# A change to a kernel

A Trainium2 kernel in raw Bass. Each change is traced through the code before it is run; then its result is given, and at the end why.

## The inputs

From the reference program:

~~~python
D_MODEL = 1024
BATCH = 1
SEQ = 512
DEPTH = 2
CHUNK = 64
Q_BLOCK = 128
EPS = 1e-6
D_PLE = 256
D_FF = 2816
A_HEADS = 8
A_KV_HEADS = 2
A_HEAD_DIM = 64
A_WINDOW = 128
A_WINDOW_CHUNKS = A_WINDOW // CHUNK
S5_CH = 256
S5_GROUP = 16
S5_GROUPS = S5_CH // S5_GROUP
S5_STATE = 64
C_HEADS = 8
C_HEAD_DIM = 64
C_Q_RANK = 256
C_KV_RANK = 128
IDX_HEADS = 4
IDX_DIM = 64
TOPK_MAX = 256
D_HEADS = 4
D_HEAD_DIM = 64
EV_WIDTHS = (A_HEADS * A_HEAD_DIM, A_KV_HEADS * A_HEAD_DIM, A_KV_HEADS * A_HEAD_DIM, S5_CH)
EV_IN = A_HEADS * A_HEAD_DIM + 2 * A_KV_HEADS * A_HEAD_DIM + S5_CH
EV_OUT = A_HEADS * A_HEAD_DIM + S5_CH
OD_WIDTHS = (C_Q_RANK, C_KV_RANK, IDX_DIM, IDX_HEADS,
             2 * D_HEADS * D_HEAD_DIM, 2 * D_HEADS * D_HEAD_DIM, 2 * D_HEADS * D_HEAD_DIM)
OD_IN = C_Q_RANK + C_KV_RANK + IDX_DIM + IDX_HEADS + 6 * D_HEADS * D_HEAD_DIM
OD_OUT = C_HEADS * C_HEAD_DIM + 2 * D_HEADS * D_HEAD_DIM
kernel_name = 'hybrid_streaming_encoder'
~~~

The reference program's inputs, by name, type and shape:

~~~text
x: float32 [1, 512, 1024]
p: float32 [2, 1, 512, 256]
norms: float32 [2, 4, 1024]
ffn_w_gate: float32 [2, 2, 1024, 2816]
ffn_w_up: float32 [2, 2, 1024, 2816]
ffn_w_down: float32 [2, 2, 2816, 1024]
ple_w_gate: float32 [2, 1024, 1024]
ple_w_proj: float32 [2, 256, 1024]
ev_w_in: float32 [1, 1024, 1024]
ev_w_out: float32 [1, 768, 1024]
a_sinks: float32 [1, 8]
s5_lam_re: float32 [1, 16, 64]
s5_lam_im: float32 [1, 16, 64]
s5_log_dt: float32 [1, 16]
s5_b_re: float32 [1, 16, 64, 16]
s5_b_im: float32 [1, 16, 64, 16]
s5_c_re: float32 [1, 16, 16, 64]
s5_c_im: float32 [1, 16, 16, 64]
s5_d: float32 [1, 16, 16]
s5_w_glu: float32 [1, 256, 256]
od_w_in: float32 [1, 1024, 1988]
od_w_out: float32 [1, 1024, 1024]
c_q_norm: float32 [1, 256]
c_kv_norm: float32 [1, 128]
c_w_uq: float32 [1, 256, 512]
c_w_uk: float32 [1, 128, 8, 64]
c_w_uv: float32 [1, 128, 8, 64]
c_w_qidx: float32 [1, 256, 256]
d_lam_q1: float32 [1, 64]
d_lam_k1: float32 [1, 64]
d_lam_q2: float32 [1, 64]
d_lam_k2: float32 [1, 64]
d_head_norm: float32 [1, 128]
final_norm: float32 [1024]
~~~

## The kernel

This version passes the check below. Parts that the changes do not touch are left out, as marked.

~~~python
from contextlib import ExitStack
import math
import concourse.bass as bass
from concourse import mybir
F32 = mybir.dt.float32
F32R = mybir.dt.float32r
I32 = mybir.dt.int32
ACT = mybir.ActivationFunctionType
ALU = mybir.AluOpType
AX_X = mybir.AxisListType.X
MULT, ADD, SUB = ALU.mult, ALU.add, ALU.subtract
P = 128
D = 1024
T = 512
FF = 2816
KD = D // P
NF = FF // P
# ... lines 18 to 25 left out
HD = 64
# ... lines 27 to 39 left out
FFN_UP, FFN_DOWN = 2 * NF, NF
PLAINS = (6, 4, 6, 4)
PLAIN_BANKS = ((0, 1), (2, 3), (5, 6), (0, 1), (2, 3), (0, 1))
SQUARED = (2, 6)
FAST_BEFORE = tuple(sum(NF - p for p in PLAINS[:f]) for f in range(4))
# ... lines 45 to 50 left out
STARTS = tuple(sum(LENGTHS[:i]) for i in range(len(LENGTHS) + 1))
# ... lines 52 to 56 left out
CHOOSING = tuple(m for m in range(NQ) if (m + 1) * QB > KEEP)
# ... lines 58 to 60 left out
D_UNITS = 4 * NQ
# ... lines 62 to 70 left out
SELECTS = {4: 1, 6: 1, 7: 5, 8: 5, 9: 4, 10: 4, 11: 4, 12: 3, 13: 4, 14: 1}
# ... lines 72 to 95 left out
def encoder(nc, A, out):
    with ExitStack() as ctx:
# ... lines 98 to 105 left out
        act_hi, at_hi = sb("act_hi", [P, NF * T], F32R)
        act_lo, at_lo = sb("act_lo", [P, NF * T], F32R)
# ... lines 108 to 127 left out
        def over(name, shape, where, dt=F32):
            return nc.alloc_sbuf_tensor_at(name, shape, dt, offset=where)
        free_hi, free_lo = at_hi + 8 * tile_bytes, at_lo + 8 * tile_bytes
# ... lines 131 to 135 left out
        prob = [over(f"prob{i}", [P, HEADS, P], a)
                for i, a in enumerate((free_lo + 24576, at_hi + 8192))]
# ... lines 138 to 142 left out
        sc_re = over("sc_re", [P, S5_J, S5_C], at_hi + 6 * tile_bytes)
        sc_im = over("sc_im", [P, S5_J, S5_C], at_hi + 7 * tile_bytes)
# ... lines 145 to 154 left out
        c_re = over("c_re", [P, S5_J, S5_P, S5_L], at_hi)
        c_im = over("c_im", [P, S5_J, S5_P, S5_L], at_hi + 4096)
        w_re = over("w_re", [P, S5_J, P], at_hi + 8192)
# ... lines 158 to 189 left out
        guess = over("guess", [P, 2, T], at_hi)
        guess_sq = over("guess_sq", [P, 2, T], at_hi + 2 * tile_bytes)
# ... lines 192 to 197 left out
                for m, a in zip(CHOOSING, (free_lo + 18432, free_lo + 16384, free_lo + 14336))]
        lam_vec = over("lam_vec", [P, 4, HD], free_lo + 19456)
        work = over("work", [P, T], free_lo + 20480)
        rank = over("rank", [P, T], free_lo + 22528)
        pt = over("pt", [P, 2, T], free_lo + 24576)
        relu = over("relu", [P, IDX, T], at_lo)
        lam_prod = over("lam_prod", [P, 2, HD], at_lo + 4 * tile_bytes)
        o_d = over("o_d", [P, 4, T], at_hi + 4 * tile_bytes)
        unused = over("unused", [P, 4, T], at_lo + 4 * tile_bytes)
        q_t = over("q_t", [P, 4, T], at_x)
        k_t = over("k_t", [P, 4, T], at_x + 8192)
        v_h = over("v_h", [P, 4, T], at_x_lo)
        sm = [over(f"sm{i}", [P, T], a) for i, a in enumerate(
            (at_t1, at_t1 + 2048, at_t2, at_t2 + 2048, at_square, at_square + 2048))]
# ... lines 212 to 217 stand in the diff
        xs_hi = over("xs_hi", [P, 4, KH, HALF], at_hi + 6 * tile_bytes, F32R)
        xs_lo = over("xs_lo", [P, 4, KH, HALF], at_hi + 14 * tile_bytes, F32R)
        corner_hi = over("corner_hi", [P, KH, HALF], at_hi + 2 * tile_bytes, F32R)
        corner_lo = over("corner_lo", [P, KH, HALF], at_hi + 4 * tile_bytes, F32R)
        part_sum = over("part_sum", [P, 4, T], at_x)
        p_raw = over("p_raw", [P, PLE_K, T], at_hi)
        p_hi = over("p_hi", [P, PLE_K, T], at_hi + 2 * tile_bytes, F32R)
        p_lo = over("p_lo", [P, PLE_K, T], at_hi + 4 * tile_bytes, F32R)
        result = over("result", [P, KD, T], free_lo)
        first_sq = over("first_sq", [P, KD, T], free_lo)
        ps = ctx.enter_context(nc.psum_tensor("ps", [P, 8, T], F32))
        scratch_u = nc.dram_tensor("scratch_u", [S5_G * S5_P, S5_L, S5_C], F32).ap()
        scratch_y = nc.dram_tensor("scratch_y", [S5_G * S5_P, S5_L, S5_C], F32).ap()
        raw_loaded = [sem(f"raw_loaded{i}") for i in range(SLOTS)]
# ... lines 232 to 248 left out
        corrected = sem("corrected")
        corrections = [0]
        tile_done = sem("tile_done")
        z_ready = sem("z_ready")
        p_loaded = sem("p_loaded")
        p_hi_ready = sem("p_hi_ready")
        p_ready = sem("p_ready")
        ple_scaled = sem("ple_scaled")
        ple_gate = sem("ple_gate")
        ple_term = sem("ple_term")
        x_free = sem("x_free")
        stored = sem("stored")
        out_ready = sem("out_ready")
        end = {n: sem(f"end_{n}") for n in ("square", "sums", "std", "rstd", "diag", "spread",
                                            "copied", "gained", "out")}
# ... lines 264 to 269 stand in the diff
        tab_act = sem("tab_act")
        tab_pe = sem("tab_pe")
        tab_taps = sem("tab_taps")
        tab_zero = sem("tab_zero")
        tab_c = sem("tab_c")
        tab_moved = sem("tab_moved")
        tab_in = sem("tab_in")
        glu_loaded = sem("glu_loaded")
        pads_ready = sem("pads_ready")
        u_moved = sem("u_moved")
        u_sorted = sem("u_sorted")
        y_moved = sem("y_moved")
        s5 = {n: sem(f"s5_{n}") for n in ("x_done", "step", "state_ready", "y_done", "y_copied",
                                          "skip_done", "gelu_done", "glu_done", "gate_ready",
                                          "prod_done", "hi_ready", "lo_ready")}
# ... lines 285 to 297 left out
        def turn_of(first, j, i=0):
            return i + (first + j) // SLOTS
        def split_hi(act, first, j, i=0):
# ... lines 301 to 307 left out
        def split_lo(dve, first, j, i=0):
            if isinstance(i, int) and first + 4 * i + j >= CHUNKS:
                return
            slot = slot_of(first, j)
            dve.wait_ge(hi_ready, i * 4 + (first + j + 1))
            dve.tensor_tensor(w_lo[:, slot], raw[:, slot], w_hi[:, slot].bitcast(F32), SUB)\
               .then_inc(split_ready, 1)
        def counted(each, f, i, b, n):
            return i * (2 * each) + (each * (b - PLAINS[f] + FAST_BEFORE[f]) + n)
        def halves_of(first, b):
            turn = 2 * (first % SLOTS)
            t2 = (turn + 4) % (2 * SLOTS)
            t4 = t2 + 1 + b % 2
            return {"own": slice(turn, turn + 2), "B11": turn, "B21": turn + 1,
                    "T13": slice((turn + 2), (turn + 4)), "T1": turn + 2, "T3": turn + 3,
                    "T24": slice(t2, t4 + 1, t4 - t2), "T2": t2, "T4": t4,
# ... lines 324 to 329 stand in the diff
        def z_base(n):
            return 0 if n == 1 else EV_IN
        def tiles_before(n, k):
            return KD * (n - 1) + k + 1
        AFTER = 8
        POOL_OUT = 2
        def sums_before(n):
            return sum(KD - 1 if m == 0 else 2 * KD - 1 - GROUP * (m in SQUARED) for m in range(n))
        def squares_before(n):
            return KD + GROUP * SQUARED.index(n)
        def gained_lo(dve, n, k):
            dve.wait_ge(x_hi_ready, KD * n + k + 1)
            if n == 0:
                dve.wait_ge(h_loaded[k // 2], 16)
            dve.scalar_tensor_tensor(out=x_lo[:, k], in0=h[:, k], scalar=gains[:, n, k:k + 1],
                                     in1=x_hi[:, k].bitcast(F32), op0=MULT, op1=SUB)\
               .then_inc(x_lo_ready, 1)
        def corrected_root(dve, i, dst, mean):
# ... lines 348 to 352 left out
            return dve.scalar_tensor_tensor(out=dst[:], in0=guess_sq[:, i], scalar=1.5,
# ... lines 354 to 358 left out
        def act_low(dve, f, t):
            dve.wait_ge(ffn_sems["act_hi_ready"], t + 1 + NF * f)
# ... lines 361 to 363 left out
        def tiles_split(j):
            return range(2 if j == 0 else 4 + 2 * j, min(6 + 2 * j, NF))
        def ffn_up_dve(dve, f, n, first):
            s = ffn_sems
            plain = PLAINS[f]
            pair = plain // 2
            def gate(t):
# ... lines 371 to 373 left out
            def up(t):
                dve.wait_ge(chunk_used, first + 2 * t + 2)
                dve.tensor_tensor(t2[:, t % 2], ps[:, PLAIN_BANKS[t][1]], rstd[:], MULT)\
                   .then_inc(s["up_scaled"], 1)
            def plain_product(t):
                dve.wait_ge(s["up_scaled"], t + 1 + NF * f)
                dve.wait_ge(s["silu_done"], t + 1 + NF * f)
                dve.tensor_tensor(act_f[:, t * T:(t + 1) * T], t2[:, t % 2], t1[:, t % 2], MULT)\
                   .then_inc(s["prod_done"], 1)
            def normalised(pair):
                rows = slice(2 * pair, 2 * pair + 2)
                dve.wait_ge(fast["x_gained"], KD * f + 2 * pair + 2)
                dve.tensor_tensor(xn[:, rows], xn[:, rows],
                                  rstd[:].unsqueeze(1).to_broadcast([P, 2, T]), MULT)\
                   .then_inc(fast["x_normed"], 1)
            def weight_sums(i, b):
                slot = slot_of(first, 2 * b)
# ... lines 391 to 408 stand in the diff
                   .then_inc(fast["t_ready"], 1)
            def own_lo(i, b, which):
                slot = slot_of(first, 2 * b)
                at = halves_of(first, b)[("own", "B22")[which]]
                src = raw_half[:, 2 * slot:2 * slot + 2] if which == 0 else raw_half[:, 2 * slot + 3]
                dve.wait_ge(hi_ready, i * 4 + (first + 2 * b + which + 1))
                dve.tensor_tensor(wf_lo[:, at], src, wf_hi[:, at].bitcast(F32), SUB)\
                   .then_inc(split_ready, 1)
            def gate_left(i, b):
                dve.wait_ge(fast["product"], counted(5, f, i, b, 4))
                dve.wait_ge(fast["copied"], counted(4, f, i, b, 1))
                dve.tensor_tensor(t1[:, b % 2, 0:HALF], ps[:, banks_of(b)[1], 0:HALF],
                                  part_sum[:, 0, HALF:], ADD).then_inc(s["gate_scaled"], 1)
            def up_right(i, b):
                dve.wait_ge(fast["copied"], counted(4, f, i, b, 4))
# ... lines 424 to 429 left out
            def product(i, b):
                dve.wait_ge(s["up_scaled"], i * 2 + (b + 1) + NF * f)
                dve.wait_ge(s["silu_done"], i * 2 + (b + 1) + NF * f)
                dve.scalar_tensor_tensor(out=act_f[:, bass.ds((i * 2 + b) * T, T)],
# ... lines 434 to 452 left out
            def residual_lo(o):
                dve.wait_ge(fast["x_hi"], 7 * f + o + 1)
                if o < 4:
                    dst, src, hi = xs_lo[:, o], x_sum[:, o], xs_hi[:, o]
                elif o == 4:
                    dst, src, hi = corner_lo[:], quarter(xn, o), corner_hi[:]
                else:
                    dst, src, hi = (quarter(a, o) for a in (x_lo, xn, x_hi))
                dve.tensor_tensor(dst, src, hi.bitcast(F32), SUB).then_inc(fast["x_ready"], 1)
            def opening_tile():
                weight_sums(pair, 1)
                gate_left(pair, 0)
                own_lo(pair, 1, 0)
                sums_lo(pair, 1, 1)
                up_right(pair, 0)
                sums_lo(pair, 1, 0)
                own_lo(pair, 1, 1)
# ... lines 470 to 475 stand in the diff
                own_lo(i, b + 1, 0)
                up_right(i, b)
                sums_lo(i, b + 1, 1)
                own_lo(i, b + 1, 1)
                up_left(i, b)
                product(i, b)
            def last_tile(i, b):
                act_low(dve, f, 0)
                act_low(dve, f, 1)
                gate_left(i, b)
                split_lo(dve, first, FFN_UP)
                up_right(i, b)
                split_lo(dve, first, FFN_UP + 1)
                up_left(i, b)
                product(i, b)
            def passage_of_six():
# ... lines 492 to 498 left out
                gate(0)
                up(0)
# ... lines 501 to 509 left out
                gate(1)
                up(1)
# ... lines 512 to 515 left out
                gate(2)
                up(2)
# ... lines 518 to 525 left out
                gate(3)
                up(3)
# ... lines 528 to 532 left out
                gate(4)
                up(4)
                sums_lo(3, 0, 1)
                plain_product(4)
                gate(5)
                sums_lo(3, 0, 0)
                up(5)
# ... lines 540 to 543 left out
            def passage_of_four():
# ... lines 545 to 547 left out
                gate(0)
                up(0)
# ... lines 550 to 557 left out
                gate(1)
                up(1)
# ... lines 560 to 569 left out
                gate(2)
                up(2)
                sums_lo(2, 0, 1)
                plain_product(2)
                gate(3)
                sums_lo(2, 0, 0)
                up(3)
# ... lines 577 to 580 left out
            if plain == 6:
# ... lines 582 to 585 left out
            fast_tile(pair, 1)
            with dve.Fori(pair + 1, NF // 2 - 1, 1) as i:
                fast_tile(i, 0)
                fast_tile(i, 1)
            fast_tile(NF // 2 - 1, 0)
            last_tile(NF // 2 - 1, 1)
        def down_dve(dve, n, first, steps, q, scale, after=None, early={}, beside=(), split=0, f=None):
# ... lines 593 to 627 left out
        def ple_dve(dve, layer, n, first, last=False):
# ... lines 629 to 671 left out
        def scale_tile(dve, n, first, j, bank, dsts):
            dve.wait_ge(chunk_used, first + j + 1)
            for dst, rows in dsts:
                last = dve.tensor_tensor(dst, ps[rows, bank], rstd[rows], MULT)
# ... lines 676 to 706 left out
        def biggest(dve, i):
# ... lines 708 to 716 left out
            less, sink = (sc[:, r, i::4].unsqueeze(2).to_broadcast([P, 2, NQ])
# ... lines 718 to 794 left out
        def s5_exp(do, dve, dst, src, n):
            k, r, a = row(K_, n), row(RES, n), row(ACC, n)
            do(dve.tensor_scalar(k, src, 1.0 / math.log(2.0), ROUND, MULT, ADD))
            do(dve.tensor_scalar(k, k, ROUND, None, SUB))
            do(dve.tensor_scalar(k, k, -126.0, 127.0, ALU.max, ALU.min))
            do(dve.scalar_tensor_tensor(out=r, in0=k, scalar=-LN2[0], in1=src, op0=MULT, op1=ADD))
# ... lines 801 to 807 left out
            do(dve.tensor_tensor(dst, a, whole.bitcast(F32), MULT))
# ... lines 809 to 851 left out
        def s5_powers_dve(dve):
# ... lines 853 to 857 left out
            while n < S5_L:
                dve_cmul(dve, pw_re[:, n + 1:2 * n + 1], pw_im[:, n + 1:2 * n + 1],
                         pw_re[:, 1:n + 1], pw_im[:, 1:n + 1],
                         pw_re[:, n:n + 1].to_broadcast([P, n, S5_J]),
                         pw_im[:, n:n + 1].to_broadcast([P, n, S5_J]), [P, n, S5_J])
                n *= 2
            TAB["powers"] = count[0]
        def powers(rising):
            return [pw[:, slice(1, S5_L + 1) if rising else slice(S5_L - 1, None, -1)]
                    .rearrange("p s j -> p j s").unsqueeze(2)
                    .to_broadcast([P, S5_J, S5_P, S5_L]) for pw in (pw_re, pw_im)]
        def each_step(small):
            return small[:].unsqueeze(3).to_broadcast([P, S5_J, S5_P, S5_L])
        def s5_inputs_dve(dve):
            dve.wait_ge(tab_in, 64)
            z = [sc[:, r].unsqueeze(2).to_broadcast(FULL) for r in (ZR, ZI)]
# ... lines 874 to 887 left out
        def s5_rotor_dve(dve, n):
# ... lines 889 to 891 left out
            dve_cmul(dve, e_re[:, :, n:2 * n], e_im[:, :, n:2 * n], e_re[:, :, 0:n],
                     e_im[:, :, 0:n], sc[:, UR].unsqueeze(2).to_broadcast(size),
                     sc[:, UI].unsqueeze(2).to_broadcast(size), size)
# ... lines 895 to 898 left out
        def s5_decay_dve(dve):
            tab_do(dve, dve.tensor_copy(decay[:], sc[:, MAG8].unsqueeze(2)
                                        .to_broadcast([P, S5_J, S5_C])))
            tab_do(dve, dve.memset(decay[:, :, 0], 0.0))
        def s5_outputs_dve(dve, part):
            def do(o, a, b, op):
                tab_do(dve, dve.tensor_tensor(o, a, b, op))
            if part == 0:
                less = minus[:, 0:1].unsqueeze(2).to_broadcast(FULL)
# ... lines 908 to 953 left out
        def od_dve(dve):
# ... lines 955 to 1013 left out
            def select(count):
                for number in range(chosen[1], min(chosen[1] + count, STEPS * len(CHOOSING))):
# ... lines 1016 to 1020 left out
                    src = rest if at else scores
# ... lines 1022 to 1033 left out
                    do(dve.max(out=top, in_=src))
                    if at < ROUNDS - 1:
                        do(dve.match_replace(out=rest, in_to_replace=top, in_values=src,
# ... lines 1037 to 1041 left out
            def mask(u):
# ... lines 1043 to 1047 left out
                added = kept[CHOOSING.index(m)][:] if kind == "c" and m in CHOOSING \
# ... lines 1049 to 1051 left out
                for s in (2 * u, 2 * u + 1):
# ... lines 1053 to 1055 left out
                    dve.tensor_tensor_reduce(
                        out=sm[s % len(sm)][:, 0:keys], in0=ps[:, 2 + s % 2, 0:keys], in1=added,
# ... lines 1058 to 1086 left out
            def d_squares():
                dve.wait_ge(od_s["d_raw"], 5 * 4)
                sums = job[:, 2, 0:2 * D_UNITS:2]
                dve.tensor_tensor(stat[:, 5], sums, sums, MULT).then_inc(od_s["d_step"], 1)
# ... lines 1091 to 1121 left out
            for j in range(OD_IN):
# ... lines 1123 to 1140 left out
                for k, at in groups_of_chunk(j + 1).items():
                    ahead = min(left, at * SELECTS.get(j, 0) // 8)
                    select(ahead)
                    mask(k)
                    mix(k - 1)
                    left -= ahead
# ... lines 1147 to 1186 left out
        def _(dve):
# ... lines 1188 to 1200 left out
            down_dve(dve, 1, STARTS[0] + FFN_UP, NF // 2, 0, 0.5,
# ... lines 1202 to 1206 left out
            down_dve(dve, 3, STARTS[3] + FFN_UP, NF // 2, 2, 0.5, lambda v: embedding_lo(v, 0), f=1)
            ple_dve(dve, 0, 3, STARTS[4])
            ffn_up_dve(dve, 2, 4, STARTS[5])
            down_dve(dve, 5, STARTS[5] + FFN_UP, NF // 2, 3, 0.5, f=2)
            od_dve(dve)
            ffn_up_dve(dve, 3, 6, STARTS[8])
            down_dve(dve, 7, STARTS[8] + FFN_UP, NF // 2, 5, 0.5, lambda v: embedding_lo(v, 1), f=3)
# ... lines 1214 to 1218 left out
            dve.tensor_tensor(t1[:, 0].rearrange("p (m q) -> p m q", m=NQ),
                              ident[:].unsqueeze(1).to_broadcast(blocks),
                              stat[:, 5, 0:NQ].unsqueeze(2).to_broadcast(blocks), MULT)\
# ... lines 1222 to 1227 left out
        def _(sp):
            sp.dma_start(gains[:], A["gains"]).then_inc(gains_loaded, 16)
            for slot in range(SLOTS):
                sp.dma_start(raw[:, slot], A["weights"][slot]).then_inc(raw_loaded[slot], 16)
                if slot == 0:
                    sp.wait_ge(h_loaded[1], 16)
            sp.dma_start(s5_par[:], A["s5_par"]).then_inc(s5_loaded, 16)
            sp.dma_start(params[:], A["params"]).then_inc(param_loaded, 16)
            sp.dma_start(sc[:, SINKS], A["sinks"]).then_inc(param_loaded, 16)
            def load(place):
                sp.wait_ge(split_ready, place - SLOTS + 1)
                sp.dma_start(raw[:, place % SLOTS], A["weights"][chunk_at(place)])\
                  .then_inc(raw_loaded[place % SLOTS], 16)
            def load_turns(begin, end):
                with sp.Fori(begin, end, 1) as i:
                    for slot in range(SLOTS):
                        sp.wait_ge(split_ready, i * SLOTS + (slot - SLOTS + 1))
                        sp.dma_start(raw[:, slot], A["weights"][bass.ds(i * SLOTS + slot, 1)]
# ... lines 1246 to 1290 left out
        def sum_squares(pool, n, between=None):
            done = sums_before(n)
            for k in range(KD - 1 if n == NORMS - 1 else KD):
                if between and k == GROUP:
                    between(pool)
                pool.wait_ge(h_ready, tiles_before(n, k))
                if k == 0:
                    pool.wait_ge(ssq_ready, n)
                    pool.tensor_tensor(sumsq[:], h[:, 0], h[:, 0], MULT).then_inc(sum_step, 1)
                    done += 1
                    continue
                if n in SQUARED and k >= GROUP:
                    pool.wait_ge(squared, squares_before(n) + k - GROUP + 1)
                else:
                    pool.tensor_tensor(square[:, k % 2], h[:, k], h[:, k], MULT)\
                        .then_inc(sum_step, 1)
                    done += 1
                    pool.wait_ge(sum_step, done)
# ... lines 1309 to 1314 stand in the diff
                              (c0_im, "s5_c_im")):
                pool.dma_start(dst[:], A[name]).then_inc(tab_in, 16)
        def placed_zero(pool):
            pool.wait_ge(chunk_used, STARTS[0] + FFN_UP + NF // 2 + 6)
            pool.memset(placed[:], 0.0).then_inc(tab_zero, 1)
        def ev_pool(pool):
            pool.memset(k_pad[:, 0:CH], 0.0).then_inc(pads_ready, 1)
            pool.memset(v_pad[:, 0:CH], 0.0).then_inc(pads_ready, 1)
            pool.memset(s_re[:, :, 0:1], 0.0).then_inc(pads_ready, 1)
            pool.memset(s_im[:, :, 0:1], 0.0).then_inc(pads_ready, 1)
            for m in range(NQ):
                if m == 2:
                    pool.wait_ge(chunk_used, STARTS[2])
                    pool.dma_start(w_glu[:], A["w_glu"]).then_inc(glu_loaded, 16)
                pool.wait_ge(ev["recip"], m + 1)
                pool.tensor_tensor(prob[m % 2][:], prob[m % 2][:],
                                   stat[:, 4 + m % 2, 0:HEADS].unsqueeze(2)
                                   .to_broadcast([P, HEADS, P]), MULT).then_inc(ev["normed"], 1)
        def load_embedding(pool, layer, segment):
            pool.wait_ge(chunk_used, STARTS[segment + 1] - NF // 2 + 3)
            pool.dma_start(p_raw[:], A["pT"][layer].rearrange("(k p) t -> p k t", p=P))\
                .then_inc(p_loaded, 16)
        def od_pool(pool):
            pool.wait_ge(chunk_used, STARTS[6])
            for dst, name in ((w_qidx, "w_qidx"), (w_uq, "w_uq"), (w_uk, "w_uk"), (w_uv, "w_uv"),
                              (lam_vec, "lam_vec")):
                pool.dma_start(dst[:], A[name]).then_inc(od_s["w_loaded"], 16)
# ... lines 1342 to 1360 left out
            def d_scale(i):
                pool.wait_ge(od_s["d_rstd"], 1)
                blocks = o_d[:, i].rearrange("p (m d) -> p m d", m=NQ)
                pool.tensor_tensor(blocks, blocks, stat[:, 5, NQ * i:NQ * i + NQ].unsqueeze(2)
                                   .to_broadcast([P, NQ, P]), MULT).then_inc(od_s["d_scaled"], 1)
            for u in range(D_UNITS, UNITS):
                pool.wait_ge(od_s["c_recip"], u - D_UNITS + 1)
                for s in (2 * u, 2 * u + 1):
                    buf = sm[s % len(sm)][:, 0:keys_of(u)]
                    pool.tensor_tensor(buf, buf, job[:, 3, s:s + 1].to_broadcast([P, keys_of(u)]),
                                       MULT).then_inc(od_s["c_normed"], 1)
                if 0 <= u - D_UNITS - 5 < 4:
                    d_scale(u - D_UNITS - 5)
        @block.gpsimd
        def _(pool):
            pool.memset(eps[:], EPS).then_inc(const_ready, 1)
            pool.memset(ones[:], 1.0).then_inc(const_ready, 1)
            pool.memset(minus[:], -1.0).then_inc(const_ready, 1)
            pool.memset(ident[:], 0.0).then_inc(const_ready, 1)
            pool.wait_ge(const_ready, 4)
# ... lines 1381 to 1397 stand in the diff
            for k in range(POOL_OUT):
                pool.tensor_scalar(result[:, k], h[:, k], gains[:, 8, k:k + 1], None, MULT)\
                    .then_inc(end["gained"], 1)
            pool.wait_ge(end["copied"], 1)
            pool.wait_ge(end["gained"], POOL_OUT)
            for k in range(POOL_OUT):
                pool.tensor_tensor(result[:, k], result[:, k], rstd[:], MULT)\
                    .then_inc(end["out"], 1)
        def root(act, n):
            act.wait_ge(ssq_ready, n + 1)
            act.activation(std[:], ps[:, 3 if n in (3, 7) else 4], ACT.Sqrt, bias=eps[:, 0:1],
                           scale=1.0 / D).then_inc(std_ready, 1)
        def latent_guesses(act):
            latent = ((std, 1.0 / (2 * P)), (sumsq, 1.0 / P))
# ... lines 1412 to 1427 left out
        def act_high(act, f, t, first=None):
            span = slice(t * T, (t + 1) * T)
            act.wait_ge(ffn_sems["prod_done"], t + 1 + NF * f)
# ... lines 1431 to 1433 left out
               .then_inc(ffn_sems["act_hi_ready"], 1)
        def tile_squared(act, n, k):
            act.wait_ge(sum_step, sums_before(n) + min(2 * k - 3, k + 2))
            act.activation(square[:, k % 2], h[:, k], ACT.Square).then_inc(squared, 1)
        def ffn_up_act(act, f, n, first, split=True):
            s = ffn_sems
            plain = PLAINS[f]
            pair = plain // 2
            def silu(tile):
                act.wait_ge(s["gate_scaled"], tile + 1 + NF * f)
                act.activation(t1[:, tile % 2], t1[:, tile % 2], ACT.Silu).then_inc(s["silu_done"], 1)
            def gained(ks):
                if n == 0:
                    act.wait_ge(sum_step, KD - 1)
# ... lines 1448 to 1453 stand in the diff
                src = raw_half[:, 2 * slot:2 * slot + 2] if which == 0 else raw_half[:, 2 * slot + 3]
                act.wait_ge(raw_loaded[slot + which], turn_of(first, 2 * b + which, i) * 16 + 16)
                if isinstance(i, int) and 2 * i + b == plain:
                    act.wait_ge(chunk_used, first + 2 * plain - (3, 0)[which])
                elif which == 0:
                    act.wait_ge(fast["product"], counted(5, f, i, b - 1, 4))
                else:
                    act.wait_ge(chunk_used, i * 4 + (first + 2 * b - 1))
# ... lines 1462 to 1473 stand in the diff
                act.wait_ge(fast["product"], counted(5, f, i, b, (1, 2, 3, 5)[which]))
                act.wait_ge(s["up_scaled" if which else "gate_scaled"], i * 2 + b + NF * f)
                act.activation(part_sum[:, which, HALF:], ps[:, bank, 0:HALF],
                               ACT.Copy).then_inc(fast["copied"], 1)
            def silu_left(i, b):
                act.wait_ge(s["gate_scaled"], i * 2 + (b + 1) + NF * f)
                act.activation(t1[:, b % 2, 0:HALF], t1[:, b % 2, 0:HALF], ACT.Silu)
            def silu_right(i, b):
                act.wait_ge(chunk_used, i * 4 + (first + 2 * b + 2))
                act.wait_ge(s["prod_done"], i * 2 + (b - 1) + NF * f)
                act.activation(t1[:, b % 2, HALF:], ps[:, banks_of(b)[0], 0:HALF], ACT.Silu)\
                   .then_inc(s["silu_done"], 1)
            def residual_hi(o):
                if o < 4:
                    act.wait_ge(fast["x_sums"], 4 * f + (1, 3, 3, 4)[o])
                    dst, src = xs_hi[:, o], x_sum[:, o]
                else:
                    if o == 4:
                        act.wait_ge(fast["x_normed"], 4 * f + 4)
                        dst = corner_hi[:]
                    else:
                        act.wait_ge(chunk_used, first + 2 * plain)
                        dst = quarter(x_hi, o)
# ... lines 1497 to 1502 stand in the diff
                own_hi(pair, 1, 0)
                copy_part(pair, 0, 3)
                sums_hi(pair, 1, 1)
# ... lines 1506 to 1513 stand in the diff
                sums_hi(i, b + 1, 0)
                own_hi(i, b + 1, 0)
                copy_part(i, b, 3)
# ... lines 1517 to 1524 stand in the diff
                copy_part(i, b, 1)
                copy_part(i, b, 2)
                act.wait_ge(fast["product"], counted(5, f, i, b, 4))
                split_hi(act, first, FFN_UP)
                copy_part(i, b, 3)
                split_hi(act, first, FFN_UP + 1)
                silu_left(i, b)
                silu_right(i, b)
            def passage_of_six():
                if split:
                    split_hi(act, first, 2)
                    split_hi(act, first, 3)
                if n == 4:
                    root(act, n)
                    gained(range(KH))
                    split_hi(act, first, 4)
                    gained(range(KH, KD))
                elif n:
                    root(act, n)
                    split_hi(act, first, 4)
                    gained(range(KD))
                else:
                    split_hi(act, first, 4)
# ... lines 1548 to 1553 stand in the diff
                split_hi(act, first, 6)
                silu(1)
                split_hi(act, first, 7)
                for o in range(4):
                    residual_hi(o)
                silu(2)
                split_hi(act, first, 8)
                split_hi(act, first, 9)
                residual_hi(4)
                silu(3)
                split_hi(act, first, 10)
                split_hi(act, first, 11)
                own_hi(3, 0, 0)
                silu(4)
                sums_hi(3, 0, 1)
                silu(5)
                sums_hi(3, 0, 0)
                residual_hi(5)
                own_hi(3, 0, 1)
                residual_hi(6)
            def passage_of_four():
                split_hi(act, first, 2)
                split_hi(act, first, 3)
                if n == 4:
                    gained(range(2))
                root(act, n)
# ... lines 1580 to 1585 stand in the diff
                    residual_hi(o)
                silu(1)
                split_hi(act, first, 6)
                residual_hi(4)
                split_hi(act, first, 7)
                own_hi(2, 0, 0)
                silu(2)
                sums_hi(2, 0, 1)
                silu(3)
                sums_hi(2, 0, 0)
                residual_hi(5)
                own_hi(2, 0, 1)
                residual_hi(6)
            if plain == 6:
                passage_of_six()
            else:
# ... lines 1602 to 1611 stand in the diff
                split_hi(act, first, AHEAD + j)
                if f is not None:
                    for t in tiles_split(j):
                        act_high(act, f, t, first)
                if j in early:
                    early[j](act)
            for j in range(steps):
                split_hi(act, first, AHEAD + steps + j)
                if j < GROUP and n < NORMS - 1:
                    gained_hi(act, n, j)
                if after and j == at:
                    after(act)
            if then:
                then(act)
            if n < NORMS - 1:
# ... lines 1627 to 1633 left out
        def ple_act(act, layer, n, first, last=False):
# ... lines 1635 to 1658 left out
        def s5_turned_act(act):
            for half in range(4):
                act.wait_ge(tab_pe, half + 1)
                dst = (w_re, w_im)[half // 2]
                act.activation(dst[:, 4 * (half % 2):4 * (half % 2) + 4],
# ... lines 1664 to 1711 left out
        def ev_act(act):
# ... lines 1713 to 1725 left out
            def gate(t):
# ... lines 1727 to 1730 left out
            gate(0)
            out_hi(act, 3)
            gate(1)
# ... lines 1734 to 1737 left out
        def od_act(act):
# ... lines 1739 to 1760 left out
            def turned(u):
# ... lines 1762 to 1774 left out
                pair = slice(2 * (u % 2), 2 * (u % 2) + 2)
                act.activation(pt_c[:, pair, 0:keys], ps[:, 5:7, 0:keys], ACT.Copy)\
# ... lines 1777 to 1867 left out
        def _(act):
            x_rows = A["xT"].rearrange("(k p) t -> p k t", p=P)
# ... lines 1870 to 1888 left out
            down_act(act, 1, STARTS[0] + FFN_UP, NF // 2, early={1: angles},
# ... lines 1890 to 1894 left out
            down_act(act, 3, STARTS[3] + FFN_UP, NF // 2, lambda a: embedding_hi(a, 0), f=1)
            ple_act(act, 0, 3, STARTS[4])
            ffn_up_act(act, 2, 4, STARTS[5])
            down_act(act, 5, STARTS[5] + FFN_UP, NF // 2, f=2)
            od_act(act)
            ffn_up_act(act, 3, 6, STARTS[8])
            down_act(act, 7, STARTS[8] + FFN_UP, NF // 2, lambda a: embedding_hi(a, 1), f=3)
# ... lines 1902 to 1908 left out
            act.wait_ge(end["sums"], 1)
# ... lines 1910 to 1913 left out
        def in_chunk(pe, first, j, bank, i=0, n=None, rhs=(x_hi, x_lo), between=None, freed=None,
                     rows=range(KD)):
# ... lines 1916 to 1936 left out
        def down_chunk(pe, first, j, group, start, stop_, rhs_hi, rhs_lo, i=0, whole=True,
                       inside={}):
# ... lines 1939 to 1958 left out
        def ffn_up_pe(pe, f, n, first):
# ... lines 1960 to 1966 left out
            plain = PLAINS[f]
            for j in range(2 if n == 4 else 0, 2 * plain):
                t, half = divmod(j, 2)
                before = [e for e in range(t) if PLAIN_BANKS[e] == PLAIN_BANKS[t]]
                if before:
                    pe.wait_ge(s[("gate_scaled", "up_scaled")[half]], before[-1] + 1 + NF * f)
# ... lines 1973 to 1984 left out
            def fast_tile(i, b):
                first_bank, left_bank, right_bank = banks_of(b)
                at = halves_of(first, b)
                def mixed(o):
                    return xs_hi[:, o], xs_lo[:, o]
                def unmixed(o):
                    if o == 4:
                        return corner_hi, corner_lo
                    return quarter(x_hi, o), quarter(x_lo, o)
                pe.wait_ge(split_ready, i * 4 + (first + 2 * b + 1))
                pe.wait_ge(fast["x_ready"], 7 * f + 5)
                pe.wait_ge(s["silu_done"], i * 2 + (b - 1) + NF * f)
                product(first_bank, at["B11"], *unmixed(4), True, False, fast["product"])
                turned = isinstance(i, int) and 2 * i + b < plain + 2
                pe.wait_ge(fast["t_ready"], counted(2, f, i, b, 1 if turned else 2))
                pe.wait_ge(s["up_scaled"], i * 2 + (b - 1) + NF * f)
                product(right_bank, at["T1"], *mixed(0), True, False, fast["product"])
                if turned:
                    pe.wait_ge(fast["t_ready"], counted(2, f, i, b, 2))
                pe.wait_ge(fast["copied"], counted(4, f, i, b, 1))
                product(first_bank, at["T2"], *mixed(1), False, False, fast["product"])
                pe.wait_ge(fast["x_ready"], 7 * f + 6)
                pe.wait_ge(s["gate_scaled"], i * 2 + (b - 1) + NF * f)
                product(left_bank, at["B21"], *unmixed(5), True, True, fast["product"])
                pe.wait_ge(fast["copied"], counted(4, f, i, b, 3))
                product(first_bank, at["T3"], *mixed(2), False, False, fast["product"])
                pe.wait_ge(split_ready, i * 4 + (first + 2 * b + 2))
                product(right_bank, at["B22"], *mixed(3), False, True, chunk_used)
                pe.wait_ge(fast["x_ready"], 7 * f + 7)
                pe.wait_ge(fast["copied"], counted(4, f, i, b, 4))
                product(first_bank, at["T4"], *unmixed(6), False, True, chunk_used)
            fast_tile(plain // 2, 0)
            fast_tile(plain // 2, 1)
            with pe.Fori(plain // 2 + 1, NF // 2, 1) as i:
                fast_tile(i, 0)
                fast_tile(i, 1)
        def down_pe(pe, first, steps, ready, between={}, tiles=None, inside={}):
            for group in range(2):
                begin = first + steps * group
                def rhs(a, m):
                    return lambda row: a[:, bass.ds((m * 2 + row) * T, T)]
# ... lines 2026 to 2038 left out
                if steps > 8:
                    with pe.Fori(0, 2, 1) as i:
# ... lines 2041 to 2052 left out
        def ffn_pe(pe, f, n, first, between={}):
            ffn_up_pe(pe, f, n, first)
            pe.wait_ge(std_ready, n + 1)
            def ready(pe, m):
                pe.wait_ge(ffn_sems["act_ready"], m * 2 + 2 + NF * f)
            down_pe(pe, first + FFN_UP, NF // 2, ready, between)
# ... lines 2059 to 2105 left out
        def s5_taps_pe(pe):
            pe.wait_ge(tab, TAB["outputs"])
            pe.wait_ge(tab_act, 5)
            for j in range(S5_J):
                for whole in (False, True):
                    for part, (b, c0, c) in enumerate(((bb_re, c0_re, c_re), (bb_im, c0_im, c_im))):
                        for half in range(2):
                            rows = slice(S5_N * half, S5_N * half + S5_N)
                            dst = ps[0:S5_P, 4 + 2 * half + j // 4, (j % 4) * P:(j % 4 + 1) * P]
                            cols, x = (dst[:, 0:S5_P], c0[rows, j])
                            if whole:
                                cols, x = (dst[:, S5_P:], c[rows, j, :, 0:S5_L - 1]
# ... lines 2118 to 2146 left out
        def scores(pe, i):
# ... lines 2148 to 2151 left out
            for m in range(NQ):
                for kv in range(2):
                    rows = slice(HD * kv, HD * kv + HD)
                    for half in range(2):
                        n = 2 * m + half
                        dst = ps[HD * half:HD * half + HD, ev_bank(i) + kv, m * P:(m + 1) * P]
                        last = pe.matmul(dst, zq[rows, i, n * CH:(n + 1) * CH],
# ... lines 2159 to 2434 left out
        def _(pe):
# ... lines 2436 to 2471 left out
            last.then_inc(end["sums"], 1)
# ... lines 2473 to 2489 left out
def layout(np, x):
    g = {k: np.asarray(v) for k, v in x.items()}
    def ffn(i, j):
        gate, up = (_out_tiles(np, g[n][i, j]) for n in ("ffn_w_gate", "ffn_w_up"))
        both = np.stack([gate, up], 1).reshape(-1, P, BLOCKS, P)
        return [both, _row_pairs(np, g["ffn_w_down"][i, j])]
    def ple(i):
        gate = _out_tiles(np, g["ple_w_gate"][i])
        proj = _row_pairs(np, g["ple_w_proj"][i])
        return [np.stack([(gate if w[0] == "G" else proj)[int(w[1])] for w in PLE_ORDER])]
# ... lines 2500 to 2509 left out
    weights = np.concatenate(chunks, 0)
# ... lines 2511 to 2522 left out
    arrays = {
        "xT": g["x"][0].T, "pT": g["p"][:, 0].transpose(0, 2, 1), "weights": weights,
# ... lines 2525 to 2538 left out
def kernel(**inputs):
# ... lines 2540 to 2544 left out
    A = {k: nc.dram_tensor("in_" + k, v.shape, mybir.dt.from_np(v.dtype), kind="ExternalInput").ap()
         for k, v in arrays.items()}
    out = nc.dram_tensor("out", (D, T), F32, kind="ExternalOutput").ap()
    encoder(nc, A, out)
    r = run_bass_kernel_spmd(nc, [{"in_" + k: v for k, v in arrays.items()}], core_ids=[0])
    return np.ascontiguousarray(r.results[0]["out"].T).reshape(1, T, D)
~~~

## The check

Each version is built for the chip and then run in the instruction-level simulator with its race detector on. The run must end, and the outputs must be finite and agree with the reference within bounds. A version can fail by a data race, a semaphore race, a deadlock, NaN or inf, wrong values, a read of memory that it has not written, or a refusal by the build. The simulator fills memory that was never written with NaN and refuses most reads of bytes that still belong to an earlier tile.

## Change 1, to the kernel above

~~~diff
--- before.py
+++ after.py
@@ -212,6 +212,7 @@
         raw_half, wf_hi, wf_lo = (a[:].rearrange("p s (h b) f -> p (s h) (b f)", h=2)
                                   for a in (raw, w_hi, w_lo))
         w_sum = over("w_sum", [P, 4, T], at_square)
+        other_sums = over("other_sums", [P, 2, T], at_hi)
         act_f = over("act_f", [P, NF * T], at_lo)
         xn = over("xn", [P, KD, T], at_lo + 6 * tile_bytes)
         x_sum = over("x_sum", [P, 4, KH, HALF], at_lo + 14 * tile_bytes)
@@ -264,6 +265,7 @@
         ffn_sems = {n: sem(f"ffn_{n}") for n in (
             "gate_scaled", "silu_done", "up_scaled", "prod_done", "act_hi_ready", "act_ready")}
         fast = {n: sem(f"fast_{n}") for n in (
+            "even_loaded", "odd_loaded", "even_added", "odd_added",
             "x_gained", "x_normed", "x_sums", "x_hi", "x_ready", "w_sums", "t_hi",
             "t_ready", "product", "copied")}
         tab = sem("tab")
@@ -324,6 +326,14 @@
                     "B22": (turn + 7) % (2 * SLOTS)}
         def banks_of(b):
             return ((5, 6, 7), (0, 1, 2))[b % 2]
+        def loaded(b):
+            return fast[("even_loaded", "odd_loaded")[b % 2]]
+        def added(b):
+            return fast[("even_added", "odd_added")[b % 2]]
+        def turns_of(f, i, b):
+            return i * 32 + (b // 2 + 1 + (FAST_BEFORE[f] - PLAINS[f]) // 2) * 32
+        def loaded_sums(b):
+            return other_sums[:] if b % 2 else w_sum[:, 0:2]
         def quarter(a, o):
             rows = slice(0, KH) if o == 4 else slice(KH, KD)
             return a[:, rows, slice(HALF, T) if o == 6 else slice(0, HALF)]
@@ -391,18 +401,15 @@
                 own = raw_half[:, 2 * slot:2 * slot + 4]
                 for k in range(2):
                     dve.wait_ge(raw_loaded[slot + k], turn_of(first, 2 * b + k, i) * 16 + 16)
-                dve.tensor_tensor(w_sum[:, 0:2], own[:, 0:4:3],
-                                  own[:, 2].unsqueeze(1).to_broadcast([P, 2, T]), ADD)\
+                dve.wait_ge(added(b), turns_of(f, i, b))
+                dve.tensor_tensor(w_sum[:, 2], loaded_sums(b)[:, 0], own[:, 3], ADD)\
                    .then_inc(fast["w_sums"], 1)
-                dve.wait_ge(fast["w_sums"], counted(3, f, i, b, 1))
-                dve.tensor_tensor(w_sum[:, 2], w_sum[:, 0], own[:, 3], ADD)\
-                   .then_inc(fast["w_sums"], 1)
-                dve.wait_ge(fast["w_sums"], counted(3, f, i, b, 2))
+                dve.wait_ge(fast["w_sums"], counted(2, f, i, b, 1))
                 dve.tensor_tensor(w_sum[:, 3], w_sum[:, 2], own[:, 1], ADD)\
                    .then_inc(fast["w_sums"], 1)
             def sums_lo(i, b, which):
                 at = halves_of(first, b)[("T24", "T13")[which]]
-                src = w_sum[:, 2:4] if which == 0 else w_sum[:, 0:2]
+                src = w_sum[:, 2:4] if which == 0 else loaded_sums(b)
                 turned = isinstance(i, int) and 2 * i + b < plain + 2
                 dve.wait_ge(fast["t_hi"], counted(2, f, i, b, 2 - which if turned else 1 + which))
                 dve.tensor_tensor(wf_lo[:, at], src, wf_hi[:, at].bitcast(F32), SUB)\
@@ -470,6 +477,7 @@
                 up_left(pair, 0)
                 product(pair, 0)
             def fast_tile(i, b):
+                dve.wait_ge(fast["t_ready"], counted(2, f, i, b, 2))
                 weight_sums(i, b + 1)
                 sums_lo(i, b + 1, 0)
                 gate_left(i, b)
@@ -1309,6 +1317,21 @@
                 pool.tensor_tensor(sumsq[:], sumsq[:], square[:, k % 2], ADD).then_inc(sum_step, 1)
                 done += 1
                 pool.wait_ge(sum_step, done)
+        def block_sums(pool, f, first):
+            plain = PLAINS[f]
+            pair = plain // 2
+            def sums(i, b):
+                dst = loaded_sums(b)
+                up = A["weights"][bass.ds(i * 4 + (first + 2 * b + 1), 1)]\
+                    .rearrange("a p b f -> (a p) (b f)")
+                pool.wait_ge(loaded(b), turns_of(f, i, b))
+                pool.dma_start(dst[:, 0], up[:, 0:T], accum_op=ADD).then_inc(added(b), 16)
+                pool.dma_start(dst[:, 1], up[:, 0:T], accum_op=ADD).then_inc(added(b), 16)
+            sums(pair, 0)
+            sums(pair, 1)
+            with pool.Fori(pair + 1, NF // 2, 1) as i:
+                sums(i, 0)
+                sums(i, 1)
         def s5_loads(pool):
             pool.wait_ge(chunk_used, STARTS[0] + FFN_UP)
             for dst, name in ((b_re, "s5_b_re"), (b_im, "s5_b_im"), (c0_re, "s5_c_re"),
@@ -1381,17 +1404,21 @@
             pool.affine_select(out=ident[:], in_=ident[:], compare_op=ALU.not_equal, fill=1.0,
                                base=0, pattern=[[-1, P]], channel_multiplier=1)\
                 .then_inc(const_ready, 1)
+            block_sums(pool, 0, STARTS[0])
             s5_loads(pool)
             sum_squares(pool, 1, placed_zero)
             pool.wait_ge(chunk_used, STARTS[1])
             ev_pool(pool)
             sum_squares(pool, 2)
+            block_sums(pool, 1, STARTS[3])
             load_embedding(pool, 0, 3)
             sum_squares(pool, 3)
             sum_squares(pool, 4)
+            block_sums(pool, 2, STARTS[5])
             sum_squares(pool, 5)
             od_pool(pool)
             sum_squares(pool, 6)
+            block_sums(pool, 3, STARTS[8])
             load_embedding(pool, 1, 8)
             sum_squares(pool, 7)
             sum_squares(pool, 8)
@@ -1448,6 +1475,16 @@
                 for k in ks:
                     act.activation(xn[:, k], h[:, k], ACT.Copy, scale=gains[:, n, k:k + 1])\
                        .then_inc(fast["x_gained"], 1)
+            def load_blocks(i, b):
+                gate, up = (A["weights"][bass.ds(i * 4 + (first + 2 * b + k), 1)]
+                            .rearrange("a p b f -> (a p) (b f)") for k in range(2))
+                dst = loaded_sums(b)
+                act.dma_start(dst[:, 0], gate[:, 0:T]).then_inc(loaded(b), 16)
+                act.dma_start(dst[:, 1], up[:, T:]).then_inc(loaded(b), 16)
+            def load_ahead(i, b):
+                act.wait_ge(fast["t_ready"], counted(2, f, i, b - 2, 2))
+                act.wait_ge(fast["w_sums"], counted(2, f, i, b - 2, 1))
+                load_blocks(i, b)
             def own_hi(i, b, which):
                 slot = slot_of(first, 2 * b)
                 at = halves_of(first, b)[("own", "B22")[which]]
@@ -1462,12 +1499,15 @@
                 act.activation(wf_hi[:, at], src, ACT.Copy).then_inc(hi_ready, 1)
             def sums_hi(i, b, which):
                 at = halves_of(first, b)[("T24", "T13")[which]]
-                src = w_sum[:, 2:4] if which == 0 else w_sum[:, 0:2]
+                src = w_sum[:, 2:4] if which == 0 else loaded_sums(b)
                 if isinstance(i, int) and 2 * i + b == plain:
                     act.wait_ge(chunk_used, first + 2 * plain - (1, 2)[which])
                 else:
                     act.wait_ge(fast["product"], counted(5, f, i, b - 1, (3, 5)[which]))
-                act.wait_ge(fast["w_sums"], counted(3, f, i, b, (3, 1)[which]))
+                if which == 0:
+                    act.wait_ge(fast["w_sums"], counted(2, f, i, b, 2))
+                else:
+                    act.wait_ge(added(b), turns_of(f, i, b))
                 act.activation(wf_hi[:, at], src, ACT.Copy).then_inc(fast["t_hi"], 1)
             def copy_part(i, b, which):
                 bank = banks_of(b)[(0, 2, 0, 0)[which]]
@@ -1497,6 +1537,7 @@
                     src = quarter(xn, o)
                 act.activation(dst, src, ACT.Copy).then_inc(fast["x_hi"], 1)
             def opening_tile():
+                load_ahead(pair, 2)
                 copy_part(pair, 0, 0)
                 copy_part(pair, 0, 1)
                 copy_part(pair, 0, 2)
@@ -1506,8 +1547,9 @@
                 silu_left(pair, 0)
                 sums_hi(pair, 1, 0)
                 own_hi(pair, 1, 1)
+                load_ahead(pair, 3)
                 silu_right(pair, 0)
-            def fast_tile(i, b):
+            def fast_tile(i, b, ahead=True):
                 copy_part(i, b, 0)
                 copy_part(i, b, 1)
                 copy_part(i, b, 2)
@@ -1517,8 +1559,11 @@
                 sums_hi(i, b + 1, 1)
                 silu_left(i, b)
                 own_hi(i, b + 1, 1)
+                if ahead:
+                    load_ahead(i, b + 3)
                 silu_right(i, b)
             def last_tile(i, b):
+                act.wait_ge(fast["t_ready"], counted(2, f, i, b, 2))
                 act_high(act, f, 0)
                 act_high(act, f, 1)
                 copy_part(i, b, 0)
@@ -1548,6 +1593,8 @@
                     split_hi(act, first, 5)
                     root(act, n)
                     gained(range(KD))
+                load_blocks(pair, 0)
+                load_blocks(pair, 1)
                 silu(0)
                 if n:
                     split_hi(act, first, 5)
@@ -1580,6 +1627,8 @@
                 gained(range(2 if n == 4 else 0, KH))
                 split_hi(act, first, 4)
                 gained(range(KH, KD))
+                load_blocks(pair, 0)
+                load_blocks(pair, 1)
                 silu(0)
                 split_hi(act, first, 5)
                 for o in range(4):
@@ -1602,10 +1651,12 @@
                 passage_of_four()
             opening_tile()
             fast_tile(pair, 1)
-            with act.Fori(pair + 1, NF // 2 - 1, 1) as i:
+            with act.Fori(pair + 1, NF // 2 - 2, 1) as i:
                 fast_tile(i, 0)
                 fast_tile(i, 1)
-            fast_tile(NF // 2 - 1, 0)
+            fast_tile(NF // 2 - 2, 0)
+            fast_tile(NF // 2 - 2, 1, ahead=False)
+            fast_tile(NF // 2 - 1, 0, ahead=False)
             last_tile(NF // 2 - 1, 1)
         def down_act(act, n, first, steps, after=None, at=AFTER, split=0, early={}, then=None, f=None):
             for j in range(split, steps):
~~~

### Trace

1. Inventory, hunk by hunk.
- `other_sums`: new [P,2,T] view at `at_hi`, 4096 bytes.
- `fast`: four new semaphores, even/odd `loaded` and `added`.
- Helpers: `loaded`, `added`, `turns_of`, `loaded_sums`.
- `weight_sums`: its first addition is gone, the second reads the loaded pair, and `w_sums` counts 2 per tile. `sums_lo` reads `loaded_sums(b)`.
- DVE `fast_tile`: new `t_ready` wait.
- Pool: `block_sums` with accumulating DMAs, called four times.
- ACT: `load_blocks`, `load_ahead`, a changed `sums_hi`, calls in both passages and the tiles, a shorter Fori, and a wait in `last_tile`.

2. Are the sums the same? `raw_half` cuts a chunk into two 512-column halves, so own[0], own[1] are gate left and right, and own[2], own[3] are up left and right. The removed line gave own[0]+own[2] and own[3]+own[2]. The DMAs load `gate[:, 0:T]` and `up[:, T:]`, then both accumulate `up[:, 0:T]`. The pairs match. Row 2 is pair[0]+own[3] and row 3 is row 2+own[1], as before.

3. Is the DRAM index right? Tile (i,b) takes chunks i*4+first+2b and the next. `load` uses `chunk_at(place)`, whose body is left out. `load_turns` waits for place-SLOTS+1 and reads `i * SLOTS + slot`, so place equals chunk in the looped turns. Whether every fast chunk is loaded that way is not printed. FFN chunks are concatenated in stream order, gate then up, so identity is supported there.

4. Do the `turns_of` values fit? NF=22 gives FAST_BEFORE = (0,16,34,50).
- f=0, i=3, b=0: 96+(1-3)*32 = 32, the first load.
- f=1, i=2: 64+(1+6)*32 = 288, the ninth; f=0 had 8 tiles of each parity.
- f=2, i=3: 96+15*32 = 576, the eighteenth, after 8+9.
- f=3, i=2: 64+24*32 = 832, the twenty-sixth, after 25.
- A middle trip, f=0 i=6 b=1: 192-64 = 128, the fourth odd tile (3,4,5,6).

Each tile gives 2*16 on both semaphores, so the numbers agree.

5. Is every tile loaded exactly once? The passage loads (pair,0) and (pair,1). `opening_tile` loads (pair,2) = (pair+1,0) and (pair,3) = (pair+1,1). `fast_tile(pair,1)` loads (pair,4) = (pair+2,0). Loop trip i loads (i+1,1) and (i+2,0); its last trip i=8 gives (9,1) and (10,0). `fast_tile(9,0)` loads (9,3) = (10,1), and the other two have `ahead=False`. Pool runs pair, then pair+1 to 10, both parities. Neither side has a surplus or a gap. The unrolled i=9 is an int, but `2 * i + b == plain` stays false there.

6. Can a load overwrite a pair still in use? `load_ahead(i,b)` waits for `t_ready` of tile b-2 at 2 and for `w_sums` at 1. The readers of the pair are the `weight_sums` row 2 addition, ACT `sums_hi(...,1)` and DVE `sums_lo(...,1)`. The first is covered by `w_sums`. The third increments `t_ready`, after waiting for `t_hi` from the second. Pool's accumulates finished before that, as both readers wait for `added`. The ACT queue's DMA therefore starts after all of them.

7. Can `loaded` or `added` be met by the wrong increments? The Trainium skill's DMA page warns about two DMAs sharing one semaphore. Here the wait needs the full 32 of both, and the next tile of that parity is loaded only after `t_ready`. That follows `added`, hence pool's passed wait on `loaded`. The next `added` increments come after both readers have passed theirs. No partial value can satisfy a wait.

8. Rows 2 and 3 of `w_sum` have one copy for both parities. `weight_sums(i,b+1)` rewrites them while tile b might be pending. The new `dve.wait_ge(fast["t_ready"], counted(2, f, i, b, 2))` closes that: for f=0, (3,1) it asks for 4, and the opening's own two `sums_lo` reach 4. `opening_tile` has no such wait, but `sums_lo(3, 0, 0)` had waited for ACT's `t_hi`, and `up(5)` and later DVE work lie between; the exact lines 540 to 543 are left out. Any DVE wait on `up_scaled` there orders the old reads.

9. `w_sum[:, 0:2]` lies on `at_square`. Could the first DMA meet the norm's squares? Both passages call `root(act, n)`, which waits for `ssq_ready` n+1, before `load_blocks`; that follows the last addition that reads a square. The sm buffers at `at_square` belong to od, which ends before norm 6's sums.

10. What else lives in at_hi to at_hi+4096? `corner_hi` begins at +2 tiles = 4096, so it only touches the end. `c_re` and `guess` belong to stages before or after the fast phase, ordered through the residual and the norm. `p_raw` is read by layer 0's embedding split, before PLE's output and norm 4; pool issues `load_embedding` after `block_sums`, and it waits late in the down phase. Act tiles 0 and 1 are written by `act_high` in `last_tile`, where `t_ready` of (10,1) at 2 is awaited first. That ends every read of the odd pair.

11. Deadlock? `opening_tile` first waits for `t_ready` (pair,0): ACT already issued both `sums_hi` and silu(5), and DVE's `sums_lo(3,0,0)` follows gate(5), which needs only PE's plain work. In a steady tile, ACT waits for `sums_lo(b+1,1)`, which sits behind `up_right(i,b)`. That waits for `copied` 4, already issued by ACT. PE's `silu_done` wait in tile b asks for the silu of tile b-2, not b. Then `silu_right` follows. Pool waits only for `loaded`, with its next work in the down phase, so no cycle appears.

12. Are raw slots freed safely? DVE still waits for raw and reads own[3] and own[1] before the `own_lo` pair increments `split_ready`. own[2] loses a reader. The `w_sums` waits printed are all changed to 2 per tile.

13. Are the operands legal? Accumulate goes from gpsimd, which the skill's DMA page requires; the plain loads go from ACT. Source and destination are 128 partitions of fp32, and rows are contiguous, with no duplicate destination. Four more semaphores cannot be totalled from the printed lines.

14. Weighing. Nothing found fails. The riskiest access is the ACT-queue DMA overwriting a pair while accumulates or splits may be using it; `act.wait_ge(fast["t_ready"], counted(2, f, i, b - 2, 2))` closes it, and the matching wait in `last_tile` closes act tiles 0 and 1. The remaining doubt is the unseen `chunk_at` and the hidden passage lines. The forecast is a pass.

Verdict before the run: it passes the check (chance of passing: 83 in 100).

### Result

The version passed the check. It also gave the right result on a Trainium2 chip.

## Why change 1 passed

A near version failed with a data race:

~~~text
RaceCondition: Single-core race (core 0)
WRITE(act_hi) without proper synchronization with prior op READ(other_sums_144) which is DVE instruction #214, but this WRITE is only synchronized with DVE instructions through #211.
Prior Instruction I-513 : DVE TensorTensor wait:S[fast_t_hi]>=32 out=[dt.float32r@w_lo_set+1024:[[4096, 128], [1, 1024]]] in=[dt.float32@other_sums_144_set:[[1024, 128], [1, 1024]], dt.float32@w_hi_set+1024:[[4096, 128], [1, 1024]]] op=AluOpType.subtract  update:S[fast_t_ready]++1
[cut]
~~~

From that version to this one:

~~~diff
--- before.py
+++ after.py
@@ -1564,4 +1564,5 @@
                 silu_right(i, b)
             def last_tile(i, b):
+                act.wait_ge(fast["t_ready"], counted(2, f, i, b, 2))
                 act_high(act, f, 0)
                 act_high(act, f, 1)
~~~

The tightest place is the end of the fast phase. `other_sums` occupies 4096 bytes at `at_hi`, the bytes of the first two tiles of `act_hi`. `act_high(act, f, 0)` and `act_high(act, f, 1)` write there, and their printed wait, `prod_done` at `t + 1 + NF * f`, was met by the early plain tiles. It says nothing about the last odd pair.

The near version lacked `act.wait_ge(fast["t_ready"], counted(2, f, i, b, 2))`. Its message names DVE #214, waiting for `fast_t_hi>=32` and reading `other_sums`. For f=0, i=10, b=1, `counted(2, ...)` is 40-10+2 = 32, so #214 is `sums_lo(10, 1, 1)`. The `act_hi` write was ordered only through #211, likely `gate_left(10, 0)`, which `silu_left` awaits through `gate_scaled`. The added wait asks for `t_ready` 32, the increment made by #214.

Earlier reuse is closed by `load_ahead`: `t_ready` at 2 for tile b-2 covers the ACT split and the DVE low split, and `w_sums` at 1 covers the row 2 addition. Each reader follows `added` at its full count, so Pool's accumulates have landed.

The deciding rule comes from the code and the message: a compute overwrite of bytes that another engine reads must be synchronized with that engine's last read, by whatever view. The skill's DMA page supplies the full-count rule.

The trace in hindsight. The forecast was right. Step 10 decided it: it named the `act_high` overwrite of the odd pair and the wait that the near run shows to be necessary; step 6 closed the other reuse. The recounts agree: 32, 288, 576 and 832 as first targets, 128 for the fourth odd tile, and the last load (10,1). Step 8 leaned on left-out DVE lines after `up(5)`, step 3 on the unseen `chunk_at`, and step 10 asserted the order against `c_re` and `guess` without quoting its lines. Step 13 left the semaphore total open. The pass settles these for this build; the chip run gave the right result.

To carry over. When a new buffer is laid over bytes that a later phase overwrites, find its last read, including the final tile where the recurring reload wait is dropped, and check that the first overwriting instruction awaits that read rather than an older count.
